# A change to a kernel

A Trainium2 kernel in Tile. Each change is traced through the code before it is run; then its result is given, and at the end why.

## The inputs

From the reference program:

~~~python
D_MODEL = 1024
BATCH = 1
SEQ = 1024
DEPTH = 2
GRID_W = 64
CTX_LEN = 256
HEAD_DIM = 64
A_HEADS = 4
A_VDIM = 2 * HEAD_DIM
A_WIDTH = A_HEADS * A_VDIM
B_HEADS = 8
B_KV_HEADS = 2
B_REP = B_HEADS // B_KV_HEADS
B_WIDTH = B_HEADS * HEAD_DIM
A_Q_COLS = A_HEADS * 2 * HEAD_DIM
A_K_COLS = A_HEADS * 2 * HEAD_DIM
A_V_COLS = A_WIDTH
B_Q_COLS = B_HEADS * HEAD_DIM
B_K_COLS = B_KV_HEADS * HEAD_DIM
B_V_COLS = B_KV_HEADS * HEAD_DIM
IN_COLS = A_Q_COLS + A_K_COLS + A_V_COLS + B_Q_COLS + B_K_COLS + B_V_COLS
IN_SPLITS = (A_Q_COLS,
             A_Q_COLS + A_K_COLS,
             A_Q_COLS + A_K_COLS + A_V_COLS,
             A_Q_COLS + A_K_COLS + A_V_COLS + B_Q_COLS,
             A_Q_COLS + A_K_COLS + A_V_COLS + B_Q_COLS + B_K_COLS)
MIX_WIDTH = A_WIDTH + B_WIDTH
CONV_WIDTH = 3
MLP_HIDDEN = 4 * D_MODEL
ROPE_THETA = 10000.0
ROPE_FREQS = HEAD_DIM // 4
Q_BLOCK = 128
N_EVEN = (DEPTH + 1) // 2
N_ODD = DEPTH // 2
N_MOD = 6
EPS = 1e-6
def setup_inputs(seed: int = 0) -> dict:
    key = jax.random.key(seed)
    ks = jax.random.split(key, 20)
    f32 = jnp.float32
    nrm = lambda k, shp: jax.random.normal(k, shp, f32)
    d = D_MODEL
    return {
        "x": nrm(ks[0], (BATCH, SEQ, d)),
        "c": nrm(ks[1], (BATCH, d)),
        "ctx": nrm(ks[2], (BATCH, CTX_LEN, d)),
        "c_ctx": nrm(ks[3], (d,)),
        "ada_w": nrm(ks[4], (DEPTH, d, N_MOD * d)) * (0.5 * d ** -0.5),
        "ada_b": nrm(ks[5], (DEPTH, N_MOD * d)) * 0.02,
        "attn_w_in": nrm(ks[6], (N_EVEN, d, IN_COLS)) * d ** -0.5,
        "attn_w_out": nrm(ks[7], (N_EVEN, MIX_WIDTH, d)) * (MIX_WIDTH ** -0.5 * DEEPNORM_BETA),
        "diff_lambda": nrm(ks[8], (N_EVEN, 4, HEAD_DIM)) * 0.1,
        "diff_subln_g": 1.0 + 0.02 * nrm(ks[9], (N_EVEN, A_VDIM)),
        "q_norm_g": 1.0 + 0.02 * nrm(ks[10], (N_EVEN, HEAD_DIM)),
        "k_norm_g": 1.0 + 0.02 * nrm(ks[11], (N_EVEN, HEAD_DIM)),
        "conv_w_in": nrm(ks[12], (N_ODD, d, 3 * d)) * d ** -0.5,
        "conv_w": nrm(ks[13], (N_ODD, CONV_WIDTH, d)) * CONV_WIDTH ** -0.5,
        "conv_b": nrm(ks[14], (N_ODD, d)) * 0.02,
        "conv_w_out": nrm(ks[15], (N_ODD, d, d)) * (d ** -0.5 * DEEPNORM_BETA),
        "mlp_w1": nrm(ks[16], (DEPTH, d, MLP_HIDDEN)) * d ** -0.5,
        "mlp_w2": nrm(ks[17], (DEPTH, MLP_HIDDEN, d)) * (MLP_HIDDEN ** -0.5 * DEEPNORM_BETA),
        "ln_g": 1.0 + 0.02 * nrm(ks[18], (DEPTH, 2, d)),
        "ln_b": 0.02 * nrm(ks[19], (DEPTH, 2, d)),
    }
def setup_inputs(seed=0):
    import zlib
    import numpy as np
    out = dict(_drawn_inputs(seed))
    spreads = {}
    factors = {'ctx': 6.614,
     'c_ctx': 3.755,
     'ada_b': 2.836,
     'diff_lambda': 8.0,
     'diff_subln_g': 46.993,
     'q_norm_g': 8.0,
     'k_norm_g': 22.656,
     'conv_b': 24.162}
    for name, (base, spread) in spreads.items():
        noise = np.random.default_rng([zlib.crc32(name.encode()), seed]).standard_normal(out[name].shape)
        drawn = base * np.exp(spread * noise) if base else spread * noise
        out[name] = __import__('jax').numpy.asarray(drawn.astype(out[name].dtype))
    for name, factor in factors.items():
        out[name] = (out[name] * factor).astype(out[name].dtype)
    return out
~~~

## The kernel

This version passes the check below. Parts that the changes do not touch are left out, as marked.

~~~python
import concourse.bass as bass
import concourse.tile as tile
from concourse import mybir
F32 = mybir.dt.float32
F32R = mybir.dt.float32r
AF = mybir.ActivationFunctionType
ALU = mybir.AluOpType
AX = mybir.AxisListType
PSUM = bass.MemoryType.PSUM
P = 128
D = 1024
T = 1024
H2 = 512
NJ = D // P
NT = T // P
CTX = 256
NC = CTX // P
KT = NC + NT
KEYS = KT * P
HID = 4096
ALPHA = 4.0 ** 0.25
EPS = 1e-6
LAM_INIT = 0.8 - 0.6
GROUPS = ((0, 4), (4, 4), (8, 2))
C_C, C_CC, C_ADAB, C_LNG, C_LNB, C_CW, C_CB, C_SUB = 0, 8, 16, 112, 144, 176, 200, 208
N_COLS = 209
HALVES = ((0, 512), (512, 512))
class Trunk:
    def __init__(self, tc, aps):
        self.tc = tc
        self.nc = tc.nc
        self.__dict__.update(aps)
    def pool(self, name, bufs=1, side=None, space=None):
        kw = dict(name=name, bufs=bufs, reuse_waits="tile")
        if side:
            kw["side"] = side
        if space is not None:
            kw["space"] = space
        return self.tc.tile_pool(**kw)
    def mm3(self, ps, lh, ll, rh, rl, start, stop):
        mm = self.nc.tensor.matmul
        mm(ps, lhsT=lh, rhs=rh, start=start, stop=False)
        mm(ps, lhsT=lh, rhs=rl, start=False, stop=False)
        mm(ps, lhsT=ll, rhs=rh, start=False, stop=stop)
    def sub(self, eng, out, a, hi):
        eng.tensor_tensor(out=out, in0=a, in1=hi.bitcast(F32), op=ALU.subtract)
    def rsqrt(self, y, a, v_in, eps):
        nc = self.nc
        nc.scalar.activation(y, v_in, AF.Ln, bias=eps)
        nc.scalar.activation(y, y, AF.Exp, scale=-0.5)
        nc.scalar.activation(a, y, AF.Square)
        nc.vector.scalar_tensor_tensor(out=a, in0=v_in, scalar=eps, in1=a, op0=ALU.add, op1=ALU.mult)
        nc.vector.tensor_scalar(out=a, in0=a, scalar1=-0.5, scalar2=1.5, op0=ALU.mult, op1=ALU.add)
        nc.vector.tensor_tensor(out=y, in0=y, in1=a, op=ALU.mult)
    def build(self):
        nc = self.nc
        nc.scalar.preload_act_table_set("natural_log_exp_and_others")
        with self.pool("const") as cp:
            self.cp = cp
            self.constants()
            with self.pool("u") as up, self.pool("one", space=PSUM) as op:
                self.up, self.op = up, op
                self.main()
    def main(self):
        qop = self.pool("qo", bufs=9, side="right")
        self.qo = qop.__enter__()
        bigp = self.pool("big", side="right")
        self.big = bigp.__enter__()
        self.project()
        self.attend()
        self.kvp.__exit__(None, None, None)
        with self.pool("gemm") as gp, self.pool("psg", space=PSUM) as pp:
            self.gp, self.pp = gp, pp
            self.acc = {}
            self.h = {}
# ... lines 76 to 79 left out
            self.hpg.__exit__(None, None, None)
            self.gp2.__exit__(None, None, None)
    def ut(self, name, dt=F32):
        return self.up.tile([P, 512], dt, name=name, tag="u", bufs=25)
    def bt(self, name, dt=F32):
        return self.big.tile([P, D], dt, name=name, tag="big", bufs=10)
    def bt_rows(self, name):
        return [x for _ in range(NC + NT >> 1) for t in [self.bt(name)] for x in (t[:, 0:512], t[:, 512:1024])]
    def one(self):
        return self.op.tile([P, 512], F32, name="one", tag="one", bufs=2)
    def constants(self):
        nc, cp = self.nc, self.cp
        self.cols_t = cols = cp.tile([P, N_COLS], F32, name="cols")
        nc.sync.dma_start(out=cols, in_=self.cols)
        self.ident = cp.tile([P, P], F32, name="ident")
        nc.sync.dma_start(out=self.ident, in_=self.ident_d)
        self.m0 = cp.tile([P, 48], F32, name="m0")
        self.m1 = cp.tile([P, 48], F32, name="m1")
        self.mc = cp.tile([P, 16], F32, name="mc")
        self.adab = cp.tile([P, 16], F32, name="adab")
        self.act = cp.tile([P, 16], F32, name="act")
# ... lines 101 to 107 left out
        self.odiv = cp.tile([P, P], F32, name="odiv")
        nc.vector.memset(self.odiv, 1.0 / D)
        self.sdiv = cp.tile([P, P], F32, name="sdiv")
        nc.vector.memset(self.sdiv, 1.0 / P)
        self.sepsm = cp.tile([P, P], F32, name="sepsm")
        nc.vector.memset(self.sepsm, EPS)
        self.eps = cp.tile([P, 1], F32, name="eps")
        nc.vector.memset(self.eps, EPS)
        self.nlam = cp.tile([P, 1], F32, name="nlam")
        with self.pool("lamp") as lpl:
            lam = lpl.tile([P, 2, 2, 64], F32, name="lam")
            nc.sync.dma_start(out=lam.rearrange("p a b d -> p (a b d)"), in_=self.lam.broadcast_to([P, 256]))
            lp = lpl.tile([P, 2, 64], F32, name="lp")
            nc.vector.tensor_tensor(out=lp, in0=lam[:, :, 0, :], in1=lam[:, :, 1, :], op=ALU.mult)
            ls = lpl.tile([P, 2], F32, name="ls")
            nc.vector.reduce_sum(out=ls, in_=lp, axis=AX.X)
            nc.scalar.activation(ls, ls, AF.Exp)
            nc.vector.scalar_tensor_tensor(out=self.nlam, in0=ls[:, 1:2], scalar=-LAM_INIT, in1=ls[:, 0:1],
                                           op0=ALU.add, op1=ALU.subtract)
        self.subg = cp.tile([P, 1], F32, name="subg")
        nc.vector.tensor_scalar(out=self.subg, in0=cols[:, C_SUB:C_SUB + 1], scalar1=1.0 - LAM_INIT, scalar2=None,
                                op0=ALU.mult)
        self.aln = cp.tile([P, 64], F32, name="aln")
        nc.vector.tensor_scalar(out=self.aln, in0=cols[:, C_LNG:C_LNG + 64], scalar1=ALPHA, scalar2=None, op0=ALU.mult)
    def act_rows(self, bc, idx):
        nc = self.nc
        for hh in range(2):
            pt = self.one()
            for jj in range(4):
                j = idx * 8 + hh * 4 + jj
                w = self.ut("spread")[:, 0:P]
                nc.vector.tensor_copy(out=w, in_=self.act[:, j:j + 1].broadcast_to([P, P]))
                nc.tensor.matmul(pt[:, jj * P:(jj + 1) * P], lhsT=w, rhs=self.ident, start=True, stop=True)
            nc.scalar.copy(out=bc[:, hh * 512:(hh + 1) * 512], in_=pt)
    def ada_dot(self, raw, bc, out, junk):
        self.nc.vector.scalar_tensor_tensor(out=junk, in0=raw, scalar=1.0, in1=bc, op0=ALU.mult, op1=ALU.mult,
                                            accum_out=out)
    def project(self):
        nc = self.nc
        cols = self.cols_t
        p1 = self.pool("p1")
        pl = p1.__enter__()
        pps = self.pool("ps1", space=PSUM)
        pp = pps.__enter__()
        def ps():
            return pp.tile([P, 512], F32, name="ps", tag="ps", bufs=6)
        hs = [[[self.ut(f"h{j}{x}", F32R) if h == 0 else pl.tile([P, H2], F32R, name=f"h{j}{x}", tag="h1", bufs=16)
                for x in "hl"] for j in range(NJ)] for h in range(2)]
        qkg = self.cp.tile([P, 2, 64], F32, name="qkg")
        def wpiece(k, c0, n, lo_eng):
            raw = self.ut("wraw")
            nc.sync.dma_start(out=raw[:, 0:n], in_=self.w_in[k * P:(k + 1) * P, c0:c0 + n])
            hi = pl.tile([P, 512], F32R, name="whi", tag="w", bufs=16)
            nc.scalar.copy(out=hi[:, 0:n], in_=raw[:, 0:n])
            lo = pl.tile([P, 512], F32R, name="wlo", tag="w", bufs=16)
            self.sub(lo_eng, lo[:, 0:n], raw[:, 0:n], hi[:, 0:n])
            return hi, lo
        def chunk(c0, n):
            with self.tc.high_priority(offset=0):
                return [wpiece(k, c0, n, nc.vector) for k in range(NJ)]
        def tmp():
            return self.ut("tmp")
        def tmpk():
            return pl.tile([P, P], F32, name="tmpk", tag="tmpk", bufs=4)
        def tokens(k, t):
            c = slice(t % 4 * P, (t % 4 + 1) * P)
            return [x[:, c] for x in hs[t // 4][k]]
        cb = self.qo.tile([P, D], F32, name="cb", tag="qo")
        ccb = self.qo.tile([P, D], F32, name="ccb", tag="qo")
# ... lines 177 to 180 left out
        def context_products(j):
            for i in (8 + j, j):
                pr = self.qo.tile([P, D], F32, name="pr", tag="qo")
                nc.gpsimd.tensor_tensor(out=pr, in0=raws.pop(0), in1=ccb, op=ALU.mult)
                products.append((pr, i))
        def context_sums():
            for _ in range(2):
                pr, i = products.pop(0)
                self.tc.keep_in_program_order(nc.scalar.activation(pr, pr, AF.Identity, accum_out=self.mc[:, i:i + 1]))
        products = []
        raws = []
        def maps(j):
            for i in (8 + j, j):
                raw = self.bt("ada")
                nc.sync.dma_start(out=raw, in_=self.adaT[0, i * P:(i + 1) * P, :])
                junk = self.up.tile([P, D], mybir.dt.bfloat16, name="junk", tag="u", bufs=25)
                self.ada_dot(raw, cb, self.m0[:, i:i + 1], junk)
                nc.vector.tensor_tensor(out=self.m0[:, i:i + 1], in0=self.m0[:, i:i + 1], in1=self.adab[:, i:i + 1], op=ALU.add)
                raws.append(raw)
        maps(0)
        for j in range(NJ):
            if j + 1 < NJ:
                maps(j + 1)
            xr = self.qo.tile([P, T], F32, name="xr", tag="qo")
# ... lines 205 to 220 left out
        ch = [self.qo.tile([P, 4, CTX], F32R, name=f"ch{j}", tag="qo") for j in range(2)]
        cl = [self.qo.tile([P, 4, CTX], F32R, name=f"cl{j}", tag="qo") for j in range(2)]
        for j in range(NJ):
            cr = self.qo.tile([P, T], F32, name="cr", tag="qo")
# ... lines 225 to 232 left out
        self.kvp = self.pool("kvp", side="right")
        kv = self.kvp.__enter__()
        self.kA = self.bt_rows("kA")
        self.kB = kv.tile([P, KT, P], F32, name="kB")
        self.vB = kv.tile([P, KT, P], F32, name="vB")
        rope = [self.ut(n).rearrange("p (t d) -> p t d", t=NT) for n in ("rc", "rs")]
        for i in range(2):
            nc.sync.dma_start(out=rope[i].rearrange("p t d -> p (t d)"), in_=self.rope[:, i * 512:(i + 1) * 512])
        nc.sync.dma_start(out=qkg.rearrange("p a d -> p (a d)"), in_=self.qkg.broadcast_to([P, 128]))
        def groups(ts, w, n, z=None):
            z = z or [ps() for _ in ts]
            for k in range(NJ):
                for t, zt in zip(ts, z):
                    if t < NC:
                        c = slice(t * P, (t + 1) * P)
                        a, b = ch[k // 4][:, k % 4, c], cl[k // 4][:, k % 4, c]
                    else:
                        a, b = tokens(k, t - NC)
                    self.mm3(zt[:, 0:n], a, b, w[k][0][:, 0:n], w[k][1][:, 0:n], k == 0, k == NJ - 1)
            return z
        def swept(ts, w, n, then):
            for g in [ts[0:2]] + [[t] for t in ts[2:-2]] + [ts[-2:]]:
                for t, z in zip(g, groups(g, w, n)):
                    then(t, z)
        def rope_to(z, t, heads, outs, t1, t2):
# ... lines 258 to 269 left out
        def gain_table(gi):
            g = qkg[:, gi, :]
            nc.vector.tensor_tensor(out=rope[0], in0=rope[0], in1=g.unsqueeze(1).broadcast_to([P, NT, 64]), op=ALU.mult)
            rv = rope[1].rearrange("p t (a f i) -> p t a f i", a=2, f=2)
            gv = g.rearrange("p (a f i) -> p a f i", a=2, f=2)
            for f in range(2):
                for a in range(2):
                    nc.vector.tensor_tensor(out=rv[:, :, a, f, :], in0=rv[:, :, a, f, :],
                                            in1=gv[:, a, 1 - f, :].unsqueeze(1).broadcast_to([P, NT, 16]), op=ALU.mult)
        def headnorm(z, heads, zn):
# ... lines 280 to 282 left out
            ss = self.cp.tile([P, 8], F32, name="ss", bufs=3)
            y = self.cp.tile([P, 8], F32, name="ssy", bufs=3)
            a = self.cp.tile([P, 8], F32, name="ssa", bufs=3)
            nc.vector.reduce_sum(out=ss[:, 0:heads], in_=sq[:, 0:n].rearrange("p (h d) -> p h d", h=heads), axis=AX.X)
            nc.vector.tensor_scalar(out=ss[:, 0:heads], in0=ss[:, 0:heads], scalar1=1.0 / 64, scalar2=None, op0=ALU.mult)
            self.rsqrt(y[:, 0:heads], a[:, 0:heads], ss[:, 0:heads], self.eps)
# ... lines 289 to 292 left out
        cb2 = self.qo.tile([P, D], F32, name="cb2", tag="qo")
        self.act_rows(cb2, 0)
        ada_left = list(range(16, 48))
        def ada_some(n):
            for _ in range(n):
                if ada_left:
                    i = ada_left.pop(0)
                    raw = self.qo.tile([P, D], F32, name="adar", tag="qo")
                    nc.sync.dma_start(out=raw, in_=self.adaT[0, i * P:(i + 1) * P, :])
                    self.ada_dot(raw, cb2, self.m0[:, i:i + 1], raw)
                    if not ada_left:
                        nc.vector.tensor_tensor(out=self.m0[:, 16:48], in0=self.m0[:, 16:48],
                                                in1=cols[:, C_ADAB + 16:C_ADAB + 48], op=ALU.add)
        for t, z in zip(range(NC), groups(range(NC), wv, 512)):
            nc.scalar.copy(out=self.vA[t], in_=z)
        tiles = list(range(NC, KT)) + list(range(NC))
        def keys_a(t, z):
            if t < NC:
                nc.scalar.copy(out=self.kA[t], in_=z)
            else:
                rope_to(z, t - NC, 8, [(self.kA[t], 0, 512)], tmp(), tmp())
            ada_some(4)
        def queries_a(t, z):
            rope_to(z, t - NC, 8, [(self.qA[h][:, t - NC, :], h * P, P) for h in range(4)], tmp(), tmp())
        def rest_b(t, z):
            nc.scalar.copy(out=self.vB[:, t, :], in_=z[:, 128:256])
            zn = tmpk()
            headnorm(z, 2, zn)
            dst = self.kB[:, t, :] if t < NC else zn
            nc.vector.tensor_tensor(out=dst.rearrange("p (h d) -> p h d", h=2), in0=zn.rearrange("p (h d) -> p h d", h=2),
                                    in1=qkg[:, 1, :].unsqueeze(1).broadcast_to([P, 2, 64]), op=ALU.mult)
            if t >= NC:
                rope_to(zn, t - NC, 2, [(self.kB[:, t, :], 0, 128)], tmpk(), zn)
        def queries_b(t, z):
            zn = headnorm(z, 8, tmp())
            rope_to(zn, t, 8, [(self.qB[h][:, t, :], h * P, P) for h in range(4)], tmp(), zn)
        swept(tiles, chunk(512, 512), 512, keys_a)
        self.qA = [self.qo.tile([P, NT, P], F32, name=f"qA{h}", tag="qo") for h in range(4)]
# ... lines 331 to 333 left out
        self.qB = [self.qo.tile([P, NT, P], F32, name=f"qB{h}", tag="qo") for h in range(4)]
        wq = chunk(1536, 512)
        for t, z in zip(range(2), groups([NC, NC + 1], wq, 512)):
            queries_b(t, z)
        self.at = Attention(self)
        for t in range(2, NT):
            z = groups([NC + t], wq, 512, [self.one()] if t == NT - 1 else None)[0]
            queries_b(t, z)
            if t == 4:
                self.at.units[0].prepare()
        pps.__exit__(None, None, None)
        p1.__exit__(None, None, None)
    def attend(self):
        with self.pool("p2") as pl:
            self.oT = []
            self.at.pl = pl
            self.at.build()
    def rsqrt0(self, y, a, v, eng):
        nc = self.nc
        nc.scalar.activation(y, v, AF.Ln)
        nc.scalar.activation(y, y, AF.Exp, scale=-0.5)
        nc.scalar.activation(a, y, AF.Square)
        eng.tensor_tensor(out=a, in0=a, in1=v, op=ALU.mult)
        nc.vector.tensor_scalar(out=a, in0=a, scalar1=-0.5, scalar2=1.5, op0=ALU.mult, op1=ALU.add)
        eng.tensor_tensor(out=y, in0=y, in1=a, op=ALU.mult)
    def ps(self):
        return self.pp.tile([P, H2], F32, name="ps", tag="ps", bufs=6)
    def stat(self):
        return self.one()
    def tmp(self):
        return self.ut("tmp")
    def lnt(self, name):
        return self.ut(name)
    def weight(self, src, early=False):
        raw = (self.gp.tile([P, T], F32, name="raw", tag="w", bufs=11) if early else
               self.rp.tile([P, T + 8], F32, name="raw", tag="raw", bufs=3)[:, 0:T])
        w = [self.gp.tile([P, T], F32R, name="w", tag="w", bufs=11) for _ in range(2)]
        self.split_weight(src, raw, *w, self.nc.gpsimd)
        return w
    def split(self, src, lo_eng, to=None):
        hi, lo = to or (self.ut("hh", F32R), self.ut("hl", F32R))
        self.nc.scalar.copy(out=hi, in_=src)
        self.sub(lo_eng, lo, src, hi)
        return hi, lo
# ... lines 378 to 394 left out
    def add_to(self, sums, j, t, n):
        nc = self.nc
        s = j % 2
        eng = (nc.vector, nc.gpsimd)[s]
        if j < 2:
            sums[s] = (t, None)
        elif j < 4:
            o = self.lnt("rs")[:, 0:n]
            eng.tensor_tensor(out=o, in0=sums[s][0], in1=t, op=ALU.add)
# ... lines 404 to 407 left out
    def out_proj(self, bigp, qop):
        self.acc_init()
        for c in range(2):
            w = self.w_first if c == 0 else [self.weight(self.w_out[(4 + k) * P:(5 + k) * P, :], True) for k in range(4)]
            hid = {}
            for h in range(2):
                for k in range(4):
                    hid[k, h] = self.split(self.oT[c * 4 + k][:, h * H2:(h + 1) * H2], self.nc.vector)
            if c == 1:
                bigp.__exit__(None, None, None)
                qop.__exit__(None, None, None)
                self.hpg = self.pool("hp", side="right")
                self.hp = self.hpg.__enter__()
                self.gp2 = self.pool("raws")
                self.rp = self.gp2.__enter__()
            self.gemm_out(w, hid, self.m0, 16, (0, (self.m0, 3)) if c == 1 else None)
    def acc_init(self):
        nc = self.nc
        for j in range(NJ):
            for h in range(2):
                a = self.acc[j, h] = self.gp.tile([P, H2], F32, name="acc", tag="acc", bufs=16)
                nc.sync.dma_start(out=a, in_=self.xT[j * P:(j + 1) * P, h * H2:(h + 1) * H2])
                nc.vector.tensor_scalar(out=a, in0=a, scalar1=ALPHA, scalar2=None, op0=ALU.mult)
    def first_weights(self):
        raws = [self.bt("wfr") for _ in range(2)]
        self.w_first = []
        for k in range(4):
            raw = raws.pop(0) if raws else self.bt("wfr")
            w = [self.bt(n, F32R) for n in ("wfh", "wfl")]
            self.split_weight(self.w_out[k * P:(k + 1) * P, :], raw, *w, self.nc.vector)
            self.w_first.append(w)
    def split_weight(self, src, raw, hi, lo, eng):
        nc = self.nc
        nc.sync.dma_start(out=raw, in_=src)
        nc.scalar.copy(out=hi, in_=raw)
        self.sub(eng, lo, raw, hi)
    def layer_norm(self, norm, h, c, n, rs):
# ... lines 445 to 451 left out
        if nxt is not None and h == 0 and c.start == 0:
            m, s0 = nxt
            gb = self.gb = self.cp.tile([P, 16], F32, name=f"gb{li}")
# ... lines 455 to 460 left out
        for s in range(2):
            nc.tensor.matmul(mean, lhsT=self.odiv, rhs=rs[s][0], start=s == 0, stop=s == 1)
        mb = self.lnt("mb")[:, 0:n]
        nc.scalar.copy(out=mb, in_=mean)
        sums = {}
        for j in range(NJ):
            acc = self.acc[j, h][:, c]
            (nc.gpsimd if j % 3 == 2 else nc.vector).tensor_tensor(out=acc, in0=acc, in1=mb, op=ALU.subtract)
            sq = self.lnt("sq")[:, 0:n]
            nc.scalar.activation(sq, acc, AF.Square)
            if j < 2:
                sums[j] = sq
            else:
                (nc.vector, nc.gpsimd)[j % 2].tensor_tensor(out=sums[j % 2], in0=sums[j % 2], in1=sq, op=ALU.add)
        var = self.one()[:, 0:n]
        for s in range(2):
            nc.tensor.matmul(var, lhsT=self.odiv, rhs=sums[s], start=s == 0, stop=s == 1)
        y, a = self.lnt("y")[:, 0:n], self.lnt("a")[:, 0:n]
        self.rsqrt(y, a, var, self.eps)
        for j in range(NJ):
            acc = self.acc[j, h][:, c]
            (nc.gpsimd if j % 3 == 2 else nc.vector).tensor_tensor(out=acc, in0=acc, in1=y, op=ALU.mult)
            if nxt is None:
                o = self.tmp()[:, 0:n]
                if j % 2:
# ... lines 486 to 494 left out
            if c.start == 0:
                self.h[j, h] = [self.hp.tile([P, H2], F32R, name="H", tag="H", bufs=32) for _ in range(2)]
            hi, lo = [t[:, c] for t in self.h[j, h]]
            nc.vector.tensor_copy(out=hi, in_=x)
            self.sub(nc.vector if j % 3 == 2 else nc.gpsimd, lo, x, hi)
        if nxt is not None:
            for j in range(NJ):
                acc = self.acc[j, h][:, c]
                nc.scalar.activation(acc, acc, AF.Identity, bias=ab[:, j:j + 1], scale=ag[:, j:j + 1])
    def gemm_in(self, w, o, n=H2):
        h, c = o // H2, slice(o % H2, o % H2 + n)
        ps = self.ps()[:, 0:n]
        for k in range(NJ):
            f = slice(k * P, (k + 1) * P)
            self.mm3(ps, w[0][:, f], w[1][:, f], self.h[k, h][0][:, c], self.h[k, h][1][:, c], k == 0, k == NJ - 1)
        return ps
    def mlp(self, l, norm):
# ... lines 512 to 514 left out
        for c in range(nchunk):
            if l == 0 and c == 1:
                cb = self.gp.tile([P, T], F32, name="cb3", tag="w", bufs=11)
# ... lines 518 to 520 left out
            def one(m, o, n):
                ps = self.gemm_in(w1[m], o, n)
                r = self.tmp()[:, 0:n]
                nc.scalar.activation(r, ps, AF.Relu)
                nc.vector.scalar_tensor_tensor(out=r, in0=ps, scalar=0.0, in1=r, op0=ALU.max, op1=ALU.mult)
                h, f = o // H2, slice(o % H2, o % H2 + n)
                if f.start == 0:
                    hid[m, h] = self.ut("hh", F32R), self.ut("hl", F32R)
                self.split(r, nc.vector, [t[:, f] for t in hid[m, h]])
            for m, s in ([(m, s) for s in HALVES for m in range(4)] if c == 0 else
# ... lines 531 to 534 left out
            if l == 0 and 1 <= c < 7:
                for i in range(c * 8 - 8, c * 8):
                    raw = self.rp.tile([P, T + 8], F32, name="raw", tag="raw", bufs=3)
# ... lines 538 to 542 left out
    def conv(self):
        nc = self.nc
        cols = self.cols_t
        for c in range(2):
            hid = {}
            for jj in range(4):
# ... lines 549 to 552 left out
                u = self.rp.tile([P, T + 8], F32, name="u", tag="raw", bufs=3)
# ... lines 554 to 556 left out
                for o, n in HALVES:
# ... lines 558 to 562 left out
                    if n < H2:
                        if o % H2 == 0:
                            zb.append(self.ut("zb"))
                        nc.scalar.copy(out=zb[-1][:, o % H2:o % H2 + n], in_=self.gemm_in(wb, o, n))
                    else:
                        zb.append(self.gemm_in(wb, o))
                for h in range(2):
                    y = self.tmp()
                    o = h * H2
                    nc.scalar.activation(y, u[:, o + 1:o + 1 + H2], AF.Identity, bias=cols[:, C_CB + j:C_CB + j + 1],
                                         scale=cols[:, C_CW + 8 + j:C_CW + 9 + j])
                    nc.vector.scalar_tensor_tensor(out=y, in0=u[:, o:o + H2], scalar=cols[:, C_CW + j:C_CW + j + 1], in1=y,
                                                   op0=ALU.mult, op1=ALU.add)
                    nc.vector.scalar_tensor_tensor(out=y, in0=u[:, o + 2:o + 2 + H2],
                                                   scalar=cols[:, C_CW + 16 + j:C_CW + 17 + j], in1=y,
                                                   op0=ALU.mult, op1=ALU.add)
                    nc.vector.tensor_tensor(out=y, in0=zb[h], in1=y, op=ALU.mult)
                    hid[jj, h] = self.split(y, nc.vector)
            w = [self.weight(self.cw_out[(c * 4 + k) * P:(c * 4 + k + 1) * P, :]) for k in range(4)]
            self.gemm_out(w, hid, self.m1, 16, (2, (self.m1, 3)) if c == 1 else None)
class Attention:
    def __init__(self, tr):
        self.t, self.nc, self.one = tr, tr.nc, tr.one
        self.units = [UnitA(self, h, b) for h in range(4) for b in range(4)]
    def kstack(self, src):
        t, nc = self.t, self.nc
        pieces = []
        for g0, gn in GROUPS:
            k1, k2 = t.ut("k1", F32R), t.ut("k2", F32R)
            tr = self.one()
            for i in range(gn):
                nc.tensor.transpose(tr[0:64, i * P:(i + 1) * P], src[g0 + i], t.ident)
            n = gn * P
            nc.scalar.copy(out=k1[0:64, 0:n], in_=tr[0:64, 0:n])
            t.sub(nc.vector, k2[0:64, 0:n], tr[0:64, 0:n], k1[0:64, 0:n])
            for k in (k1, k2):
                nc.sync.dma_start(out=k[64:128, 0:n].bitcast(F32), in_=k[0:64, 0:n].bitcast(F32))
            pieces.append((k1, k2))
        return pieces
    def qstack(self, src, t0):
        t, nc = self.t, self.nc
        q = [t.ut(f"q{s}", F32R) for s in range(2)]
        tr = self.one()
        for i in range(4):
            nc.tensor.transpose(tr[:, i * P:(i + 1) * P], src[:, t0 + i, :], t.ident)
        for s in range(2):
            r, o = slice(s * 64, s * 64 + 64), slice(64 - s * 64, 128 - s * 64)
            nc.scalar.activation(q[s][r, :], tr[r, :], AF.Copy, scale=0.125)
            nc.vector.scalar_tensor_tensor(out=q[s][o, :], in0=tr[r, :], scalar=0.125,
                                           in1=q[s][r, :].bitcast(F32), op0=ALU.mult, op1=ALU.subtract)
        return q
    def softmax(self, q, c, k):
        nc, pl = self.nc, self.pl
        s = self.pp.tile([P, 1536], F32, name="s", tag="s", bufs=2)
        for (g0, gn), (k1, k2) in zip(GROUPS, k):
            o = s[:, g0 * P:(g0 + gn) * P]
            nc.tensor.matmul(o, lhsT=q[:, c], rhs=k1[:, 0:gn * P], start=True, stop=False)
            nc.tensor.matmul(o, lhsT=q[:, c], rhs=k2[:, 0:gn * P], start=False, stop=True)
        mx = pl.tile([P, 1], F32, name="mx", bufs=4)
        nc.vector.reduce_max(out=mx, in_=s[:, 0:KEYS], axis=AX.X, negate=True)
        e = pl.tile([P, KEYS], F32, name="e", tag="e", bufs=6)
        sm = pl.tile([P, 1], F32, name="sm", bufs=6)
        nc.scalar.activation(e, s[:, 0:KEYS], AF.Exp, bias=mx, accum_out=sm)
        return e, sm
    def transposed(self, e, pt, i, ev):
        t, nc = self.t, self.nc
        for g, (g0, gn) in enumerate(GROUPS):
            tr = self.one()
            for k in range(gn):
                nc.tensor.transpose(tr[:, k * P:(k + 1) * P], e[:, (g0 + k) * P:(g0 + k + 1) * P], t.ident)
            if i == 0:
                pt.append(self.pl.tile([P, gn, 256], F32, name="pt", tag="pt", bufs=8) if gn == 4 else
                          t.ut("pt").rearrange("p (k q) -> p k q", k=gn))
            o, v = pt[g][:, 0:gn, i * P:(i + 1) * P], tr[:, 0:gn * P].rearrange("p (k q) -> p k q", q=P)
            if ev[g]:
                nc.scalar.copy(out=o, in_=v)
            else:
                nc.vector.tensor_copy(out=o, in_=v)
    def build(self):
        t = self.t
        units = self.units
        steps = [(u, i) for u in units for i in range(2)]
        n = len(steps)
        psa = t.pool("ps2", space=PSUM)
        self.pp = psa.__enter__()
        grouped = Grouped(self)
        def prepare(k):
            if k % 2 == 0 and 2 <= k + 2 < n:
                units[k // 2 + 1].prepare()
            elif k == n - PRM["gp"]:
                grouped.prepare(0)
        def weights(k):
            if 0 <= k - 2 < n:
                u, i = steps[k - 2]
                u.weights(i)
        def scores(k):
            if k < n:
                u, i = steps[k]
                u.scores(i)
        def values(k):
            j = k - 2
            if 0 <= j < n and j % 2 == 1:
                units[j // 2].values()
                if j == n - 1:
                    t.first_weights()
        def finish(k):
            j = k - 4
            if 0 <= j < n and j % 4 == 3:
                units[j // 2].finish()
        for k in range(n + 4):
            if k == n:
                psa.__exit__(None, None, None)
                psb = t.pool("ps3", space=PSUM)
                grouped.pp = psb.__enter__()
                grouped.first()
            for f, offset in ((prepare, 60), (weights, 40), (scores, None), (values, 0), (finish, 0)):
                if offset is None:
                    f(k)
                else:
                    with t.tc.high_priority(offset=offset):
                        f(k)
        grouped.build()
        psb.__exit__(None, None, None)
class Unit:
    def __init__(self, at, h, b):
        self.at, self.h, self.b = at, h, b
        self.e = {}
    def prepare(self):
        at, h, b, st = self.at, self.h, self.b, type(self).state
        if b == 0:
            self.keys()
        if b % 2 == 0:
            st["q"] = at.qstack(self.queries(), b * 2)
        self.q, self.k = st["q"], st["k"]
    def out(self):
        st = type(self).state
        if self.b == 0:
            st["ot"] = self.at.t.qo.tile([P, T], F32, name="ot", tag="qo")
            self.at.t.oT.append(st["ot"])
        self.ot = st["ot"]
        return self.ot[:, self.b * 256:(self.b + 1) * 256]
    def cols(self, i):
        return slice((self.b % 2) * 256 + i * P, (self.b % 2) * 256 + (i + 1) * P)
class UnitA(Unit):
    state = {}
    def keys(self):
        t, h = self.at.t, self.h
        UnitA.state["k"] = [self.at.kstack([k[:, h * P + s * 64:h * P + s * 64 + 64] for k in t.kA]) for s in range(2)]
    def queries(self):
        return self.at.t.qA[self.h]
    def scores(self, i):
        at, t, nc, pl, c = self.at, self.at.t, self.at.nc, self.at.pl, self.cols(i)
        e0, s0 = at.softmax(self.q[0], c, self.k[0])
        e1, s1 = at.softmax(self.q[1], c, self.k[1])
        cc = pl.tile([P, 1], F32, name="cc", bufs=4)
        nc.vector.reciprocal(out=cc, in_=s1)
        nc.vector.scalar_tensor_tensor(out=cc, in0=cc, scalar=s0, in1=t.nlam, op0=ALU.mult, op1=ALU.mult)
        nc.vector.scalar_tensor_tensor(out=e0, in0=e1, scalar=cc, in1=e0, op0=ALU.mult, op1=ALU.add)
        if self.b % 2 == 0 and i == 0:
            UnitA.state["dg"] = pl.tile([P, 512], F32, name="dg", tag="dg", bufs=2)
        self.dg = UnitA.state["dg"]
        c2 = pl.tile([P, 1], F32, name="c2", bufs=4)
        nc.vector.tensor_tensor(out=c2, in0=s0, in1=s0, op=ALU.mult)
        nc.gpsimd.tensor_tensor(out=self.dg[:, c], in0=t.ident, in1=c2.broadcast_to([P, P]), op=ALU.mult)
        self.e[i] = e0
    def weights(self, i):
        if i == 0:
            self.pt = []
        self.at.transposed(self.e.pop(i), self.pt, i, (1, 1, 1))
    def values(self):
        at, t, nc, h, b = self.at, self.at.t, self.at.nc, self.h, self.b
        pv = at.one()
        for kt in range(KT):
            nc.tensor.matmul(pv[:, 0:256], lhsT=t.vA[kt][:, h * P:(h + 1) * P], rhs=self.pt[kt // 4][:, kt % 4, :],
                             start=kt == 0, stop=kt == KT - 1)
        nc.scalar.copy(out=self.out(), in_=pv[:, 0:256])
    def finish(self):
        at, t, nc, pl = self.at, self.at.t, self.at.nc, self.at.pl
        u = self.ot[:, (self.b - 1) * 256:(self.b + 1) * 256]
        sq = t.ut("sq")
        nc.scalar.activation(sq, u, AF.Square)
        nrm = at.one()
        nc.tensor.matmul(nrm, lhsT=t.sdiv, rhs=sq, start=True, stop=False)
        nc.tensor.matmul(nrm, lhsT=t.sepsm, rhs=self.dg, start=False, stop=True)
        v = t.ut("v2")
        nc.scalar.copy(out=v, in_=nrm)
        y = t.ut("y")
        t.rsqrt0(y, sq, v, nc.vector)
        nc.vector.scalar_tensor_tensor(out=u, in0=u, scalar=t.subg, in1=y, op0=ALU.mult, op1=ALU.mult)
PRM = dict(gp=2, pin=0, lag=3, dlag=3, fold="PPPPVPPPPV", p_prep=60, p_max=None, p_pv=None, prep_at=5, max_at=-2, qd="VA", mev="AV", rc="V", pvo="A", NPT=8)
class Grouped:
    def __init__(self, at):
        t = at.t
        self.at, self.t, self.nc, self.one = at, t, t.nc, t.one
        self.ones = at.pl.tile([P, 64], F32, name="ones")
        t.nc.gpsimd.memset(self.ones, 1.0)
        self.q, self.q2, self.k = {}, {}, {}
        self.pt, self.sum, self.pv = {}, {}, {}
    def pe(self, f, *a, pin=0, **kw):
        x = f(*a, **kw)
        if PRM["pin"] or pin:
            self.t.tc.keep_in_program_order(x)
    def bank(self):
        return self.pp.tile([P, 512], F32, name="s", tag="s", bufs=5)
    def kstack(self, src):
        t, nc = self.t, self.nc
        pieces = []
        for g0, gn in GROUPS:
            k1, k2 = t.ut("k1", F32R), t.ut("k2", F32R)
            tr = self.one()
            for i in range(gn):
                self.pe(nc.tensor.transpose, tr[0:64, i * P:(i + 1) * P], src[g0 + i], t.ident)
            n = gn * P
            nc.scalar.copy(out=k1[0:64, 0:n], in_=tr[0:64, 0:n])
            t.sub(nc.vector, k2[0:64, 0:n], tr[0:64, 0:n], k1[0:64, 0:n])
            nc.sync.dma_start(out=k1[64:128, 0:n].bitcast(F32), in_=k1[0:64, 0:n].bitcast(F32))
            nc.gpsimd.tensor_copy(out=k2[64:128, 0:n], in_=self.ones[64:128, 0:1].broadcast_to([64, n]))
            pieces.append((k1, k2))
        return pieces
    def prepare(self, j):
        t, nc = self.t, self.nc
        p, b = j // 2, j % 2
        if j % 4 == 0:
            g = p // 2
            self.k[g] = self.kstack([t.kB[:, i, g * 64:(g + 1) * 64] for i in range(KT)])
        q = self.q[j] = [t.ut(f"q{s}", F32R) for s in range(2)]
        q2 = self.q2[j] = [t.ut(f"q2{s}", F32R) for s in range(2)]
        tr = self.one()
        for i in range(4):
            self.pe(nc.tensor.transpose, tr[:, i * P:(i + 1) * P], t.qB[p][:, b * 4 + i, :], t.ident)
        for s in range(2):
            r, o = slice(s * 64, s * 64 + 64), slice(64 - s * 64, 128 - s * 64)
            nc.scalar.activation(q[s][r, :], tr[r, :], AF.Copy, scale=0.125)
            if PRM["qd"][s] == "A":
                nc.scalar.activation(q2[s][0:64, :], tr[r, :], AF.Copy, scale=0.125)
            else:
                nc.vector.tensor_scalar(out=q2[s][0:64, :], in0=tr[r, :], scalar1=0.125, scalar2=None, op0=ALU.mult)
            nc.vector.scalar_tensor_tensor(out=q[s][o, :], in0=tr[r, :], scalar=0.125,
                                           in1=q[s][r, :].bitcast(F32), op0=ALU.mult, op1=ALU.subtract)
    def maximum(self, j, i, s):
        nc = self.nc
        mx = self.at.pl.tile([P, 4], F32, name="mx3", bufs=4)
        for g, ((g0, gn), (k1, _)) in enumerate(zip(GROUPS, self.k[j // 4])):
            o = self.bank()
            self.pe(nc.tensor.matmul, o[:, 0:gn * P], lhsT=self.q[j][s][:, i * P:(i + 1) * P], rhs=k1[:, 0:gn * P], start=True,
                             stop=True)
            nc.vector.reduce_max(out=mx[:, g:g + 1], in_=o[:, 0:gn * P], axis=AX.X)
        c = 64 - s * 64
        nc.vector.reduce_max(out=self.w[j % 2][:, i, c:c + 1], in_=mx[:, 0:3], axis=AX.X, negate=True)
    def shifts(self, j):
        nc = self.nc
        tr = self.one()
        for i in range(4):
            self.pe(nc.tensor.transpose, tr[:, i * P:(i + 1) * P], self.w[j % 2][:, i, :], self.t.ident)
        for s in range(2):
            o, v = self.q2[j][s][64:128, :], tr[64 - s * 64:128 - s * 64, :]
            if PRM["mev"][s] == "A":
                nc.scalar.copy(out=o, in_=v)
            else:
                nc.vector.tensor_copy(out=o, in_=v)
    def exponentials(self, j, kt):
        nc, pl = self.nc, self.at.pl
        k1, k2 = self.k[j // 4][kt // 4]
        c = slice(kt % 4 * P, (kt % 4 + 1) * P)
        pt = self.pt[j, kt] = pl.tile([P, 2, 512], F32, name="pt", tag="pt", bufs=PRM["NPT"])
        if kt == 0:
            self.sum[j] = pl.tile([P, KEYS], F32, name="e", tag="e", bufs=6)
        for s in range(2):
            o = self.bank()
            self.pe(nc.tensor.matmul, o, lhsT=k1[:, c], rhs=self.q[j][s], start=True, stop=False)
            self.pe(nc.tensor.matmul, o, lhsT=k2[:, c], rhs=self.q2[j][s], start=False, stop=True)
            nc.scalar.activation(pt[:, s, :], o, AF.Exp)
        f = self.sum[j][:, 0:1024].rearrange("p (s q) -> p s q", s=2)
        if kt > 0:
            eng = nc.gpsimd if PRM["fold"][kt] == "P" else nc.vector
            eng.tensor_tensor(out=f, in0=self.pt[j, 0] if kt == 1 else f, in1=pt, op=ALU.add)
    def values(self, j, kt):
        t, nc, g = self.t, self.nc, j // 4
        if kt == 0:
            self.pv[j] = self.pp.tile([P, 512], F32, name="pv", tag="pv", bufs=1)
        pt = self.pt.pop((j, kt))
        for s in range(2):
            self.pe(nc.tensor.matmul, self.pv[j][s * 64:(s + 1) * 64, :], lhsT=t.vB[:, kt, g * 64:(g + 1) * 64], rhs=pt[:, s, :],
                             start=kt == 0, stop=kt == KT - 1, tile_position=(0, s * 64), pin=s)
    def finish(self, j):
        t, nc = self.t, self.nc
        if j % 2 == 0:
            t.oT.append(t.qo.tile([P, T], F32, name="ot", tag="qo"))
        o = t.oT[-1][:, j % 2 * 512:(j % 2 + 1) * 512]
        if PRM["pvo"] == "A":
            nc.scalar.copy(out=o, in_=self.pv[j])
        else:
            nc.vector.tensor_copy(out=o, in_=self.pv[j])
    def divide(self, j):
        t, nc = self.t, self.nc
        o = t.oT[-1][:, j % 2 * 512:(j % 2 + 1) * 512]
        sm = self.one()
        for s in range(2):
            self.pe(nc.tensor.matmul, sm[s * 64:(s + 1) * 64, :], lhsT=self.ones, rhs=self.sum[j][:, s * 512:(s + 1) * 512],
                             start=True, stop=True, tile_position=(0, s * 64))
        r, a = t.ut("r"), t.ut("ra")
        nc.scalar.activation(r, sm, AF.Ln)
        nc.scalar.activation(r, r, AF.Exp, scale=-1.0)
        nc.vector.tensor_tensor(out=a, in0=sm, in1=r, op=ALU.mult)
        nc.vector.scalar_tensor_tensor(out=r, in0=a, scalar=2.0, in1=r, op0=ALU.subtract, op1=ALU.mult)
        nc.vector.scalar_tensor_tensor(out=o, in0=o, scalar=-1.0, in1=r, op0=ALU.mult, op1=ALU.mult)
    def first(self):
        self.w = [self.at.pl.tile([P, 4, P], F32, name="dg", tag="dg", bufs=2) for _ in range(2)]
        for w in self.w:
            self.nc.gpsimd.memset(w, 0.0)
        for i in range(4):
            for s in range(2):
                self.maximum(0, i, s)
        self.shifts(0)
        self.prepare(1)
        for k in range(PRM["max_at"], 0):
            self.ahead(k)
    def build(self):
        n = 8 * KT
        for k in range(n + PRM["lag"] + PRM["dlag"]):
            j, kt = divmod(k, KT)
            if k < n:
                if kt == PRM["prep_at"] and j + 2 < 8:
                    self.pri("p_prep", self.prepare, j + 2)
                self.exponentials(j, kt)
                self.ahead(k)
            v = k - PRM["lag"]
            if 0 <= v < n:
                self.pri("p_pv", self.values, *divmod(v, KT))
                if v % KT == KT - 1:
                    self.finish(v // KT)
            v -= PRM["dlag"]
            if v >= 0 and v % KT == KT - 1:
                self.divide(v // KT)
    def ahead(self, k):
        j, m = divmod(k - PRM["max_at"], KT)
        if 0 < j + 1 < 8:
            if m < 8:
                self.pri("p_max", self.maximum, j + 1, m // 2, m % 2)
            if m == 8:
                self.pri("p_max", self.shifts, j + 1)
    def pri(self, key, f, *a):
        if PRM[key] is None:
            return f(*a)
        with self.t.tc.high_priority(offset=PRM[key]):
            return f(*a)
def body(tc, **aps):
    Trunk(tc, aps).build()
_NAMES = ("xT", "ctxT", "cols", "adaT", "w_in", "w_out", "lam", "qkg", "cw_in", "cw_out", "w1", "w2", "rope", "ident_d")
def _layout(x, c, ctx, c_ctx, ada_w, ada_b, attn_w_in, attn_w_out, diff_lambda, diff_subln_g, q_norm_g, k_norm_g,
            conv_w_in, conv_w, conv_b, conv_w_out, mlp_w1, mlp_w2, ln_g, ln_b):
    import numpy as np
    def a(v):
        return np.asarray(v)
    def cols(v):
        return a(v).reshape(-1, P).T
    def mtiles(w):
        k, n = w.shape
        return w.reshape(k // P, P, n // P, P).transpose(2, 1, 0, 3).reshape(n // P, P, k)
    f = np.float32
    tok = np.arange(T)
    pos = np.stack([tok // 64, tok % 64], axis=-1).astype(f)
    inv = f(10000.0) ** (-np.arange(16, dtype=f) / f(16))
    ang = (pos[:, :, None] * inv).astype(f)
    cos, sin = np.cos(ang), np.sin(ang)
    ct = np.stack([cos, cos], axis=2).reshape(T, 64)
    st = np.stack([-sin, sin], axis=2).reshape(T, 64)
    rope = np.stack([ct, st]).reshape(2, NT, P, 64).transpose(2, 0, 1, 3).reshape(P, 2 * NT * 64)
    packed = np.concatenate([cols(c), cols(c_ctx), cols(ada_b), cols(ln_g), cols(ln_b), cols(conv_w), cols(conv_b),
                             cols(diff_subln_g)], axis=1)
    arrays = dict(
        xT=a(x)[0].T, ctxT=a(ctx)[0].T, cols=packed, adaT=a(ada_w).transpose(0, 2, 1), w_in=a(attn_w_in)[0],
        w_out=a(attn_w_out)[0], lam=a(diff_lambda).reshape(1, 256),
        qkg=np.concatenate([a(q_norm_g).reshape(1, 64), a(k_norm_g).reshape(1, 64)], axis=1),
        cw_in=mtiles(a(conv_w_in)[0]), cw_out=a(conv_w_out)[0],
        w1=np.stack([mtiles(a(mlp_w1)[l]) for l in range(2)]), w2=a(mlp_w2),
        rope=rope.astype(f), ident_d=np.eye(P, dtype=f))
    return {n: np.ascontiguousarray(arrays[n]) for n in _NAMES}
def kernel(**inputs):
    import numpy as np
    import concourse.bacc as bacc
    from concourse.bass_utils import run_bass_kernel_spmd
    arrays = _layout(**inputs)
    nc = bacc.Bacc("TRN2", target_bir_lowering=False, num_devices=1)
    aps = {n: nc.dram_tensor(f"in_{n}", v.shape, F32, kind="ExternalInput").ap() for n, v in arrays.items()}
    aps["out"] = nc.dram_tensor("out_0", (D, T), F32, kind="ExternalOutput").ap()
    with tile.TileContext(nc) as tc:
        body(tc, **aps)
    r = run_bass_kernel_spmd(nc, [{f"in_{n}": v for n, v in arrays.items()}], core_ids=[0])
    return np.ascontiguousarray(r.results[0]["out_0"].T)[None]
~~~

## The check

Each version is built for the chip and then run in the instruction-level simulator with its race detector on. The run must end, and the outputs must be finite and agree with the reference within bounds. A version can fail by a data race, a semaphore race, a deadlock, NaN or inf, wrong values, a read of memory that it has not written, or a refusal by the build. The simulator fills memory that was never written with NaN and refuses most reads of bytes that still belong to an earlier tile. Tile gives a tile its slot at its first write; tiles of one tag take their slots in the order in which the code first writes them, while other ready work may be reordered; a deadlock over slots is found when the kernel is built.

## Change 1, to the kernel above

~~~diff
--- before.py
+++ after.py
@@ -649,8 +649,10 @@
         def prepare(k):
             if k % 2 == 0 and 2 <= k + 2 < n:
                 units[k // 2 + 1].prepare()
-            elif k == n - PRM["gp"]:
+            if k == n - PRM["gp"]:
                 grouped.prepare(0)
+            if k == n - PRM["gp2"]:
+                grouped.prepare(1)
         def weights(k):
             if 0 <= k - 2 < n:
                 u, i = steps[k - 2]
@@ -674,7 +676,13 @@
                 psa.__exit__(None, None, None)
                 psb = t.pool("ps3", space=PSUM)
                 grouped.pp = psb.__enter__()
-                grouped.first()
+                grouped.shifts(0)
+                for m in range(PRM["max_at"], 0):
+                    grouped.ahead(m)
+            i, r = divmod(k - n + PRM["first"][0], PRM["first"][1])
+            if 0 <= i and r == 0:
+                for m in range(i * PRM["first"][2], min(8, (i + 1) * PRM["first"][2])):
+                    grouped.pri("p_first", grouped.maximum, 0, m // 2, m % 2, self.pp)
             for f, offset in ((prepare, 60), (weights, 40), (scores, None), (values, 0), (finish, 0)):
                 if offset is None:
                     f(k)
@@ -749,7 +757,7 @@
         y = t.ut("y")
         t.rsqrt0(y, sq, v, nc.vector)
         nc.vector.scalar_tensor_tensor(out=u, in0=u, scalar=t.subg, in1=y, op0=ALU.mult, op1=ALU.mult)
-PRM = dict(gp=2, pin=0, lag=3, dlag=3, fold="PPPPVPPPPV", p_prep=60, p_max=None, p_pv=None, prep_at=5, max_at=-2, qd="VA", mev="AV", rc="V", pvo="A", NPT=8)
+PRM = dict(gp=10, gp2=2, first=(4, 1, 2), p_first=None, pin=0, lag=3, dlag=3, fold="PPPPVPPPPV", p_prep=60, p_max=None, p_pv=None, prep_at=5, max_at=-2, qd="VA", mev="AV", rc="V", pvo="A", NPT=8)
 class Grouped:
     def __init__(self, at):
         t = at.t
@@ -757,6 +765,7 @@
         self.ones = at.pl.tile([P, 64], F32, name="ones")
         t.nc.gpsimd.memset(self.ones, 1.0)
         self.q, self.q2, self.k = {}, {}, {}
+        self.w = None
         self.pt, self.sum, self.pv = {}, {}, {}
     def pe(self, f, *a, pin=0, **kw):
         x = f(*a, **kw)
@@ -799,15 +808,26 @@
                 nc.vector.tensor_scalar(out=q2[s][0:64, :], in0=tr[r, :], scalar1=0.125, scalar2=None, op0=ALU.mult)
             nc.vector.scalar_tensor_tensor(out=q[s][o, :], in0=tr[r, :], scalar=0.125,
                                            in1=q[s][r, :].bitcast(F32), op0=ALU.mult, op1=ALU.subtract)
-    def maximum(self, j, i, s):
-        nc = self.nc
+    def maximum(self, j, i, s, early=None):
+        nc = self.nc
+        c = 64 - s * 64
+        if early:
+            if self.w is None:
+                self.w = [self.t.ut("w").rearrange("p (i q) -> p i q", i=4) for _ in range(2)]
+                for w in self.w:
+                    nc.gpsimd.memset(w, 0.0)
+            o = early.tile([P, 1536], F32, name="s", tag="s", bufs=2)
+            for (g0, gn), (k1, _) in zip(GROUPS, self.k[0]):
+                self.pe(nc.tensor.matmul, o[:, g0 * P:(g0 + gn) * P], lhsT=self.q[j][s][:, i * P:(i + 1) * P],
+                        rhs=k1[:, 0:gn * P], start=True, stop=True)
+            nc.vector.reduce_max(out=self.w[j % 2][:, i, c:c + 1], in_=o[:, 0:KEYS], axis=AX.X, negate=True)
+            return
         mx = self.at.pl.tile([P, 4], F32, name="mx3", bufs=4)
         for g, ((g0, gn), (k1, _)) in enumerate(zip(GROUPS, self.k[j // 4])):
             o = self.bank()
             self.pe(nc.tensor.matmul, o[:, 0:gn * P], lhsT=self.q[j][s][:, i * P:(i + 1) * P], rhs=k1[:, 0:gn * P], start=True,
                              stop=True)
             nc.vector.reduce_max(out=mx[:, g:g + 1], in_=o[:, 0:gn * P], axis=AX.X)
-        c = 64 - s * 64
         nc.vector.reduce_max(out=self.w[j % 2][:, i, c:c + 1], in_=mx[:, 0:3], axis=AX.X, negate=True)
     def shifts(self, j):
         nc = self.nc
@@ -866,17 +886,6 @@
         nc.vector.tensor_tensor(out=a, in0=sm, in1=r, op=ALU.mult)
         nc.vector.scalar_tensor_tensor(out=r, in0=a, scalar=2.0, in1=r, op0=ALU.subtract, op1=ALU.mult)
         nc.vector.scalar_tensor_tensor(out=o, in0=o, scalar=-1.0, in1=r, op0=ALU.mult, op1=ALU.mult)
-    def first(self):
-        self.w = [self.at.pl.tile([P, 4, P], F32, name="dg", tag="dg", bufs=2) for _ in range(2)]
-        for w in self.w:
-            self.nc.gpsimd.memset(w, 0.0)
-        for i in range(4):
-            for s in range(2):
-                self.maximum(0, i, s)
-        self.shifts(0)
-        self.prepare(1)
-        for k in range(PRM["max_at"], 0):
-            self.ahead(k)
     def build(self):
         n = 8 * KT
         for k in range(n + PRM["lag"] + PRM["dlag"]):
~~~

### Trace

1. Hunks in order.
 - `prepare`: the `elif` becomes `if`, and `grouped.prepare(0)` runs at `k == n - gp`. A second call, `grouped.prepare(1)`, is at `n - gp2`. Both use tag `u` and tag `one`.
 - `build`: `grouped.first()` is replaced by `shifts(0)` and `ahead`. Maxima for group 0 are spread over k by `PRM["first"]`, and they use `self.pp` of the ps2 pool (tag `s`).
 - `PRM`: gp=10, gp2=2, first=(4,1,2), p_first=None.
 - `__init__`: `self.w = None`.
 - `maximum`: the new `early` branch makes two `w` tiles from tag `u`, one `o` tile from tag `s` with bufs=2, and one `reduce_max`.
 - `first` is removed, and with it two `dg` tiles.

2. Trip numbers. There are 16 units with 2 steps each, so n = 32. `grouped.prepare(0)` is at k=22 and `grouped.prepare(1)` at k=30. For the maxima, `divmod(k - 28, 1)` gives i = 0 at k=28 with m = 0, 1. Then k=29, 30 and 31 take m = 2,3, 4,5 and 6,7. At k=32, i = 4 and `range(8, 8)` is empty, so the exited ps2 pool is not used again.

3. Operands. `o` is [128,1536] fp32, 6 KiB or three banks. The groups write columns 0–511, 512–1023 and 1024–1279, each inside one bank with `start=True`, so each matmul keeps to one PSUM bank, the limit the Trainium skill's PSUM page states. `reduce_max` on VectorE reads PSUM and writes an SBUF column, with `KEYS` = 1280 columns, all of them written. Legal.

4. Is `w` written before it is read? `memset(w, 0.0)` covers both tiles, and the maxima fill columns 64 and 0. `shifts` transposes `self.w[0][:, i, :]`, a 128-column slice of the 4x128 view. The content is sound, and `self.q[0]` and `self.k[0]` come from k=22. What remains is slots.

5. Tag `u` has `bufs=25`. Its users in this phase up to k=27:
 - `UnitA.keys`: two `kstack` calls of 3 groups x 2 tiles, 12 tiles.
 - `qstack`: 2 tiles for every two units.
 - `transposed`: one `pt` per unit.
 - `finish`: `sq`, `v2` and `y`. All three are live at once, since `t.rsqrt0(y, sq, v, nc.vector)` uses `sq` as its `a`.
 - `Grouped.prepare(0)`: 6 key tiles, 2 `q` and 2 `q2`, 10 tiles.

6. k=22. `units[12].prepare()` is head 3, b=0, and asks for 12 + 2 tiles; `grouped.prepare(0)` then asks for 10. Head 2's 12 keys and 2 q are still needed by scores(22) and scores(23). Can those run first? They use no `u` tile. Tag `e` has 6 slots: e0(20), e0(21), e0(22), e0(23) and one e1 make 5. So they run, head 2's 14 slots return, and the 24 new tiles fit. `pt` of unit 10 takes the 25th.

7. k=23, `finish` of unit 9. When values(10) is done, `sq` takes the slot of `pt`. Live is then 24 + 1 = 25, and `v2` has no slot. Is this already stuck? The q pair of units 12 and 13 is last read by scores(24..27).
 - Tag `e` holds e0(23) until weights(23), which is behind weights(22), whose `pt` comes after `v2` and `y`.
 - scores(26) peaks at e0(23..26) plus one e1, 5 slots.
 - scores(27) places e0(27) as the fifth and its e1 takes the sixth. Its second score matmul still needs only an `s` slot, which is free.
 - `dg` of unit 12 gets its slot when the `nrm` matmul has read the old one, which needs only `sq`.

 Both q tiles are thus released, and `v2` and `y` get exactly two slots. This one squeezes through when the scheduler runs the later ready scores.

8. Next trips. After finish(9) the lasting tiles are head 3 keys 12, grouped keys 6 and grouped q 4: 22. k=24 adds `pt(11)`, freed by values(11) at k=25. At k=26 `units[14].prepare()` (b=2) adds 2 q tiles, giving 24. `pt(12)` makes 25 and is freed by values(12) at k=27.

9. k=27, j=23, j % 4 == 3, so `units[11].finish()`. `sq` takes the last slot: 24 + 1 = 25. `v2` must wait for a release among these:
 - head 3 keys: read by scores(28..31);
 - q of units 14 and 15: read by scores(28..31);
 - grouped keys and q, q2: read by the maxima and later by `exponentials`, so kept past k=32;
 - `sq` itself: kept until after `y`.

 So only scores(28..31) can release a slot.

10. Can those scores run as in step 7? At k=28 the new block is coded before them:
`grouped.pri("p_first", grouped.maximum, 0, m // 2, m % 2, self.pp)`
with m = 0 and m = 1. Each takes `early.tile([P, 1536], F32, name="s", tag="s", bufs=2)` from the pool and tag that `softmax` uses. By the order of first writes within a tag, the two `o` tiles take slots ahead of the `s` tiles of scores(28). Both `s` slots are then held by `o` tiles.

11. What releases an `o`? Only `nc.vector.reduce_max(out=self.w[j % 2][:, i, c:c + 1], in_=o[:, 0:KEYS], ...)`. It writes `w`, whose first write is `nc.gpsimd.memset(w, 0.0)`, on a `u` tile. These `w` tiles are first written at k=28, after `v2` and `y` of finish(11) at k=27, in the same tag. So `w` waits for `v2` and `y`, which wait for scores(28..31), which wait for an `s` slot, which waits for the `reduce_max` into `w`. The cycle is closed.

12. Is there another way out? `e` slots play no part. The `pt(13)` tile at k=28 comes after `w`. Nothing among the 24 dies earlier: head 3's six pairs are all read in each of the four remaining steps through `zip(GROUPS, k)`, and q of unit 14 is first written at k=26, ahead of `sq` at k=27. `p_first` is None, so no priority is involved, and an earlier `w` would be against the tag's order. The 25 slots are exactly used, so no schedule finds a spare one.

13. Remaining places. Without `first`, the `dg` slots are no longer taken by `w`; `w` is kept in `u` for the whole grouped phase, which only adds pressure. `grouped.prepare(1)` at k=30 precedes the `self.k[0]` readers and makes no keys (`1 % 4`), which is fine. The left-out lines lie outside this phase's slot count.

14. Weighing. The values, operands and bank use all trace clean. The slot cycle at k=27–28 between tag `u` (25) and tag `s` (2) follows from counts alone and holds on every schedule. The forecast is a deadlock over slots found at build time.

Verdict before the run: it deadlocks (chance of passing: 6 in 100).

### Result

The version deadlocked.

~~~text
DeadlockException: Deadlock detected!
Tile wfh_4852 (needed by I-4855, InstTensorCopy from kernel.py::442) is waiting for a slot of tag 'big' of pool 'big' (bufs=10); all of that tag's slots are held by vA_685, vA_686, vA_687, vA_688, vA_689, wfh_4841, wfh_4846, wfl_4842, wfl_4847, wfr_4851.
Tile s_4499 (needed by I-4500, InstMatmult from kernel.py::619) is waiting for a slot of tag 's' (without tag= or offset=, a tile's tag is its name) of pool 'ps2' (bufs=2); all of that tag's slots are held by s_4470, s_4475.
Tile v2_4456 (needed by I-4457, InstTensorCopy from kernel.py::756) is waiting for a slot of tag 'u' of pool 'u' (bufs=25); all of that tag's slots are held by k1_3977, k1_3988, k1_3999, k1_4008, k1_4019, k1_4030, k1_4050, k1_4061, k1_4072, k2_3978, k2_3989, k2_4000, k2_4009, k2_4020, k2_4031, k2_4051, k2_4062, k2_4073, q0_4081, q0_4330, q1_4082, q1_4331, q20_4083, q21_4084, sq_4451.
Tile one_4541 (needed by I-4542, InstMatmult from kernel.py::632) is waiting for a slot of tag 'one' (without tag= or offset=, a tile's tag is its name) of pool 'one' (bufs=2); all of that tag's slots are held by one_4453, one_4494.
If the tiles on a line above must be live at the same time, raise bufs= for their tag or give some of them another tag.
  line 958, in kernel: with tile.TileContext(nc) as tc:
~~~

## Trying a fix

Steps 9 to 11 found this fault. Tag 'u' is full up to sq_4451 while v2_4456 waits; s_4470 and s_4475 are the two maxima tiles, whose `reduce_max` needs `w` behind v2; s_4499 belongs to the scores. Placing `w` in the free `qA[3]` slot of 'qo' breaks the cycle.

~~~diff
--- before.py
+++ after.py
@@ -814,5 +814,6 @@
         if early:
             if self.w is None:
-                self.w = [self.t.ut("w").rearrange("p (i q) -> p i q", i=4) for _ in range(2)]
+                both = self.t.qo.tile([P, 2, 4, P], F32, name="w", tag="qo")
+                self.w = [both[:, b, :, :] for b in range(2)]
                 for w in self.w:
                     nc.gpsimd.memset(w, 0.0)
~~~

One 4 KiB `qo` tile holds both halves, so no space is added. `qA[3]` is last read at k=26, and later `ot` tiles can take the `qB` slots as each is transposed. The maxima then release 's', and scores(28..31) free 14 'u' slots for v2 and y. The risk is tag 'e': e0(27..31) and e1(31) fill all six slots, as in step 7. Chance of passing: 83 in 100.

The patched version passed the check.

The run shows that `w` gets a `qo` slot and that the scores release tag `u` in time. It does not show which `qo` slot `w` takes, or whether tag `e` was full at that point, and the patched version was not run on a chip. The patch cures the fault and keeps the early maxima and both early `prepare` calls. It gives up one `qo` slot until `shifts(7)`, so the `ot` tiles of finish(0), finish(2) and finish(4) depend on the `qB` slots. No other printed line needs mending.

## Why change 1 failed

The deciding rule is that tiles of one tag take slots in the order of their first writes in the code, as the check states. Before the change, the group-0 maxima ran after `ps2` had closed, with `w` in tag `dg` and the score tiles in a pool of their own. So their score tiles could not queue ahead of those of `softmax`, and `w` did not wait for a slot of tag `u`.

On a chip. The build stops while the instructions are being ordered, so no program exists and nothing reaches a chip.

The trace in hindsight. Steps 9 to 11 decided it: the holder list of tag `u` agrees with step 9's count of 25, `sq` included.

Step 13 is false in "`grouped.prepare(1)` at k=30 precedes the `self.k[0]` readers": the maxima at k=28 and k=29 already read `self.k[0]`. Its other point holds, since `1 % 4` makes no keys.

The failing run settles step 7's doubt: the build got past `units[9].finish()`, as the blocked `v2` stands beside the later q pair. The patched version bears out steps 9 to 11 from the other side: with `gp=10` and the early maxima kept, moving `w` alone out of tag `u` was enough.

To carry over. When work is moved earlier so that it holds slots of a shared tag and also draws another tag ahead of its old users, count the live tiles at each later first write. Then check whether the tiles that must be released depend on the users now queued behind the moved work.
